# A change to a kernel

A Trainium2 kernel in raw Bass. Each change is traced through the code before it is run; then its result is given, and at the end why.

## The inputs

From the reference program:

~~~python
D_MODEL = 1024
BATCH = 1
SEQ = 1024
DEPTH = 2
MIX_WIDTH = D_MODEL
A_WIDTH = MIX_WIDTH // 2
B_WIDTH = MIX_WIDTH - A_WIDTH
A_HEADS = 4
A_V_HEAD = A_WIDTH // A_HEADS
A_QK_HEAD = A_V_HEAD // 2
B_HEAD = 64
B_Q_HEADS = B_WIDTH // B_HEAD
B_KV_HEADS = 2
B_REP = B_Q_HEADS // B_KV_HEADS
GRID_W = 64
ROPE_THETA = 10000.0
NUM_BUCKETS = 32
MAX_DISTANCE = 128
Q_BLOCK = 128
EPS = 1e-6
SPLIT_SIZES = [A_WIDTH, A_WIDTH, A_WIDTH, A_WIDTH,
               B_WIDTH, B_KV_HEADS * B_HEAD, B_KV_HEADS * B_HEAD, B_WIDTH]
IN_COLS = sum(SPLIT_SIZES)
SPLIT_POINTS = [int(v) for v in np.cumsum(SPLIT_SIZES)[:-1]]
D_MIX = D_MODEL
A_WIDTH_2 = D_MIX // 2
A_GROUPS = 8
A_GDIM = A_WIDTH_2 // A_GROUPS
CHUNK = 128
B_HEADS = 8
HEAD_DIM = (D_MIX - A_WIDTH_2) // B_HEADS
B_WIDTH_2 = B_HEADS * HEAD_DIM
IDX_HEADS = 8
IDX_DIM = HEAD_DIM
TOPK_MAX = 256
LN_EPS = 1e-5
ALPHA = (2.0 * DEPTH) ** 0.25
BETA = (8.0 * DEPTH) ** -0.25
D_IN = sum(SPLITS)
_drawn_inputs = setup_inputs
def setup_inputs(seed=0):
    out = dict(first_inputs(seed))
    for name, value in second_inputs(seed + 1).items():
        if name != "x":
            out[name + "_2"] = value
    return out
def setup_inputs(seed=0):
    import zlib
    import numpy as np
    out = dict(_drawn_inputs(seed))
    spreads = {}
    factors = {'q_norm_g': 8.0,
     'k_norm_g': 8.0,
     'v_norm_g_2': 31.692,
     'v_norm_b_2': 29.407,
     'b_spatial_2': 8.0}
    for name, (base, spread) in spreads.items():
        noise = np.random.default_rng([zlib.crc32(name.encode()), seed]).standard_normal(out[name].shape)
        drawn = base * np.exp(spread * noise) if base else spread * noise
        out[name] = __import__('jax').numpy.asarray(drawn.astype(out[name].dtype))
    for name, factor in factors.items():
        out[name] = (out[name] * factor).astype(out[name].dtype)
    return out
~~~

## The kernel

This version passes the check below. Parts that the changes do not touch are left out, as marked.

~~~python
import math
from contextlib import ExitStack
import numpy as np
import concourse.bass as bass
from concourse import mybir
ALU = mybir.AluOpType
ACT = mybir.ActivationFunctionType
F32 = mybir.dt.float32
F32R = mybir.dt.float32r
I32 = mybir.dt.int32
BF16 = mybir.dt.bfloat16
AX = mybir.AxisListType.X
P = 128
BANK = 512
D = 1024
S = 1024
T = S // P
K = D // P
HALF = S // BANK
DEPTH = 2
HD = 64
A_HEADS = 4
B_HEADS = 8
NUM_BUCKETS = 32
NREL = 2 * S - 1
EPS = 1e-6
LN_EPS = 1e-5
THETA = 10000.0
TOPK = 256
# ... lines 30 to 32 left out
def unique(name):
    _named[name] = _named.get(name, 0) + 1
    return name if _named[name] == 1 else f"{name}_{_named[name]}"
# ... lines 36 to 39 left out
        self.block = self.ctx.enter_context(self.nc.Block())
        return self
    def sem(self, name):
        s = self.nc.alloc_semaphore(unique(name))
        self.sems.append(s)
        return s
# ... lines 46 to 53 left out
                def _(sp):
                    for s in used:
                        sp.sem_clear(s)
# ... lines 57 to 60 left out
        self.eng, self.sem, self.n = eng, sem, 0
# ... lines 62 to 66 left out
    rows = S // HD
    row = np.repeat(np.arange(rows, dtype=np.float32), 64)
# ... lines 69 to 92 left out
def build(nc, a, out):
    with ExitStack() as ctx:
        def sb(name, shape, dt=F32, c=ctx):
            return c.enter_context(nc.sbuf_tensor(unique(name), shape, dt))
        ps = ctx.enter_context(nc.psum_tensor("ps", [P, 8, BANK], F32))
        ident = sb("ident", [P, P])
# ... lines 99 to 101 left out
        bias_rows = nc.dram_tensor("bias_rows", [A_HEADS, 2 * S], F32, kind="Internal")
        bias_tiles = nc.dram_tensor("bias_tiles", [A_HEADS * P, 2 * S - P], F32, kind="Internal").ap()
        env = dict(bias_tiles=bias_tiles, ps=ps, ident=ident, ones_mean=ones_mean, nhalf=nhalf, sb=sb, xcur=xcur,
                   bias_rows=bias_rows)
# ... lines 106 to 108 left out
        env.update(cond=sb("cond", [P, K]), rope2=sb("rope2", [P, T, 2, HD]))
# ... lines 110 to 115 left out
            def _(sp):
                sp.dma_start(out, xcur).then_inc(done, 16)
                sp.wait_ge(done, 16)
# ... lines 119 to 122 left out
        rows = c.enter_context(nc.sbuf_tensor("rows", [A_HEADS, 2 * S], F32))
        ps, ident = env["ps"], env["ident"]
# ... lines 125 to 140 left out
            def _(pool):
                nc.gpsimd.memset(ident[:, :], 0.0).then_inc(zeroed, 1)
                nc.gpsimd.memset(env["ones_mean"][:, :], 1.0 / P)
                nc.gpsimd.memset(env["nhalf"][:, :], -0.5)
                pool.wait_ge(zeroed, 1)
                nc.gpsimd.affine_select(out=ident[:, :], in_=ident[:, :], compare_op=ALU.not_equal, fill=1.0,
                                        base=0, pattern=[[-1, P]], channel_multiplier=1)
            @ph.block.tensor
            def _(pe):
                pe.wait_ge(loaded, 32)
                for n in range(4):
                    nc.tensor.matmul(ps[0:A_HEADS, n, :], relb[:, :], onehot[:, n * BANK:(n + 1) * BANK],
                                     start=True, stop=True).then_inc(mult, 1)
            @ph.block.vector
            def _(dve):
                for n in range(4):
                    dve.wait_ge(mult, n + 1)
                    nc.vector.tensor_copy(rows[:, n * BANK:(n + 1) * BANK], ps[0:A_HEADS, n, :]).then_inc(copied, 1)
def norm_phase(nc, env, gain_cols, bias_cols, hh, hl, centred, eps):
    ps, ident, nhalf = env["ps"], env["ident"], env["nhalf"]
    with ExitStack() as c:
        def sb(name, shape, dt=F32):
            return c.enter_context(nc.sbuf_tensor(unique(name), shape, dt))
# ... lines 164 to 167 left out
        st = sb("n_st", [P, T, 2, 6])
# ... lines 169 to 171 left out
        with Phase(nc) as ph:
# ... lines 173 to 177 left out
            Q = T // 2
            @ph.block.sync
            def _(sp):
                for t in range(T):
                    sp.dma_start(xt[:, t, :], env["xcur"][t * P:(t + 1) * P, :]).then_inc(x_in[t], 16)
            @ph.block.gpsimd
            def _(pool):
                for h in range(2):
                    pool.wait_ge(var_ready, h + 1)
                    nc.gpsimd.tensor_tensor(rstd[:, h * Q:(h + 1) * Q], var[:, h * Q:(h + 1) * Q],
                                            nhalf[:, 0:1].broadcast_to([P, Q]), ALU.pow).then_inc(rstd_ready, 1)
# ... lines 189 to 249 left out
def project_phase(nc, env, src_h, src_l, groups, split_src=None, vector_work=None):
    ps = env["ps"]
# ... lines 252 to 255 left out
        def sb(name, shape, dt=F32):
            return c.enter_context(nc.sbuf_tensor(unique(name), shape, dt))
# ... lines 258 to 263 left out
        for g, (_, n, kind, _) in enumerate(groups):
# ... lines 265 to 287 left out
            def _(sp):
                for ch in range(C):
                    g, k = divmod(ch, K)
                    if ch >= R:
                        sp.wait_ge(lo_done, ch - R + 1)
                    w, n = groups[g][0], groups[g][1]
                    sp.dma_start(raw[:, ch % R, 0:n], w(k)).then_inc(w_in[ch % R], 16)
# ... lines 295 to 415 left out
def rope_phase(nc, env, items, cos_sin, gain_rows, eps, interleaved=True):
    normed = gain_rows is not None
    split = "(n two)" if interleaved else "(two n)"
    with ExitStack() as c:
        def sb(name, shape, dt=F32):
            return c.enter_context(nc.sbuf_tensor(unique(name), shape, dt))
# ... lines 422 to 435 left out
            def _(act):
                for u, (t, j) in enumerate(units if normed else []):
                    n = items[j][1] * HD
                    if u >= 2:
                        act.wait_ge(summed, u - 1)
                    nc.scalar.activation(sq[:, u % 2, 0:n], items[j][0][:, t, 0:n], ACT.Square).then_inc(squared, 1)
            @ph.block.gpsimd
            def _(pool):
                if normed:
                    pool.wait_ge(summed, len(units) + 1)
                    nc.gpsimd.tensor_tensor(rstd[:, :, :].rearrange("p t h -> p (t h)"),
                                            ss[:, :, :].rearrange("p t h -> p (t h)"),
                                            env["nhalf"][:, 0:1].broadcast_to([P, T * nh]), ALU.pow).then_inc(powed, 1)
# ... lines 449 to 491 left out
def attend_phase(nc, env, tag, stacks, heads, values, dv, maps, bias=None, load_bias=None, causal=False,
                 finish=None):
    ps, ident = env["ps"], env["ident"]
    Z = len(stacks)
    QB = 4
    NSB = len(heads) * 2
    keys = lambda qb: (qb + 1) * P if causal else S
    tiles = lambda s: QB * (s + 1) if causal else T
# ... lines 500 to 503 left out
    with ExitStack() as c:
        def sb(name, shape, dt=F32):
            return c.enter_context(nc.sbuf_tensor(unique(tag + name), shape, dt))
        pr = sb("prob", [P, 2, maps, S])
        at = sb("attn", [P, 2, QB, S])
        stg = at[:, 0, 0:3, :].rearrange("p z (t c) -> p z t c", c=2 * HD)
        SLOTS = 4 if merged else 2
        ath = sb("attn_t_hi", [P, SLOTS, BANK], F32R)
        atl = sb("attn_t_lo", [P, SLOTS, BANK], F32R)
        nm = sb("neg_max", [P, 2, 2])
        sums = sb("sums", [P, 2, 2])
        rr = sb("recip", [P, 2, 2])
# ... lines 516 to 518 left out
        with Phase(nc) as ph:
# ... lines 520 to 535 left out
            def halves(z):
                v = stg[:, z % 3, :, :].rearrange("p t (two d) -> p t two d", two=2)
                return v
# ... lines 539 to 541 left out
            def _(sp):
                if load_bias is not None:
                    load_bias(sp).then_inc(bias_in, 16)
# ... lines 545 to 556 left out
            def query_tile(b):
                return QB * (b // QB % 2) + b % QB
# ... lines 559 to 633 left out
            def _(dve):
# ... lines 635 to 713 left out
                def finish_dve_a(n):
# ... lines 715 to 725 left out
                    else:
                        dve.wait_ge(mean_done, n + 1)
                        nc.vector.tensor_scalar(var4[:, :], ps[:, 7, 0:QB], finish["eps"], None,
                                                ALU.add).then_inc(var_done, 1)
                def finish_dve_b(n):
# ... lines 731 to 734 left out
                    ins.then_inc(diag_done, 1)
# ... lines 736 to 744 left out
            def _(pool):
                if not merged:
                    for n in range(NSB):
                        pool.wait_ge(var_done, n + 1)
                        nc.gpsimd.tensor_tensor(var4[:, :], var4[:, :], env["nhalf"][:, 0:1].broadcast_to([P, QB]),
                                                ALU.pow).then_inc(pow_done, 1)
            @ph.block.tensor
            def _(pe):
                for z, (_, _, kind) in enumerate(stacks):
# ... lines 754 to 760 left out
                    for t in range(T):
                        mm = nc.tensor.transpose(ps[:, 2 * (z % 4) + t // 4, (t % 4) * P:(t % 4 + 1) * P],
                                                 stg[:, z % 3, t, :], ident[:, :])
                    mm.then_inc(turned, 1)
                pe.wait_ge(ev_act, Z)
                pe.wait_ge(ev_dve, Z)
                pe.wait_ge(v_lo, 1)
                free = exped if bias is None else shifted
                def turn(n, j):
                    kk = first_tile[n] + j
                    pe.wait_ge(at_done, QB * (n + 1))
                    if kk >= 2:
                        pe.wait_ge(tl_done, kk - 1)
                    for i in range(tile_cols(n, j), QB):
                        mm = nc.tensor.transpose(ps[:, 4 + kk % 2, i * P:(i + 1) * P],
                                                 at[:, n % 2, i, j * P:(j + 1) * P], ident[:, :])
                    mm.then_inc(t_done, 1)
                def product(n, j):
                    kk = first_tile[n] + j
                    lo = tile_cols(n, j) * P
                    pe.wait_ge(tl_done, kk + 1)
                    if j == 0 and merged and n >= 2:
                        pe.wait_ge(tail_done, n - 1)
                    if j == 0 and not merged and n >= 1:
                        pe.wait_ge(o_read, n)
# ... lines 786 to 790 left out
                    for e, (lhs, rhs) in enumerate(terms):
                        mm = nc.tensor.matmul(ps[:, 6 + (n % 2 if merged else 0), lo:], lhs, rhs, start=(j == 0 and e == 0),
                                              stop=(j == sb_tiles[n] - 1 and e == len(terms) - 1))
                    mm.then_inc(pv_done, 1)
                def scores(b):
                    qb = query_tile(b)
                    kn = keys(qb)
                    for m in range(maps):
# ... lines 799 to 802 left out
                        for k0 in range(0, kn, BANK):
# ... lines 804 to 807 left out
                            mm = nc.tensor.matmul(o, lhs, kll[:, k0:k0 + w], start=False, stop=True)
                        mm.then_inc(sc_done, 1)
                def run(g):
                    n, i = divmod(g, QB)
                    if g == 0:
                        scores(0)
                    if i == 0 and g + 1 < NB:
                        scores(g + 1)
                    for sbk, j in tiles_of(g):
                        turn(sbk, j)
                    if i > 0 and merged and g + 1 < NB:
                        scores(g + 1)
                    for sbk, j in tiles_of(g - 1):
                        product(sbk, j)
                    if i > 0 and not merged and g + 1 < NB:
                        scores(g + 1)
                    if not merged and i == 2 and 0 <= n - 2 < NSB:
                        pe.wait_ge(o_sq_done, n - 1)
                        if n >= 3:
                            pe.wait_ge(tail_done, n - 2)
                        for q in range(QB):
                            mm = nc.tensor.matmul(ps[:, 7, q:q + 1], osq[:, q * P:(q + 1) * P],
                                                  env["ones_mean"][:, 0:1], start=True, stop=True)
                        mm.then_inc(mean_done, 1)
                    if not merged and i == 3 and 0 <= n - 2 < NSB:
                        pe.wait_ge(diag_done, n - 1)
# ... lines 834 to 839 stand in the diff
            return c.enter_context(nc.sbuf_tensor(unique(name), shape, dt))
        xt = sb("f_x", [P, T, D])
        sq = sb("f_sq", [P, 2, D])
        ss = sb("f_ss", [P, T])
        rstd = sb("f_rstd", [P, T])
        with Phase(nc) as ph:
            x_in = ph.sems_of("x_in", T)
            squared, var_done, pow_done, own, row_done, stored, gain_in = [ph.sem(n) for n in (
# ... lines 848 to 858 left out
            def _(act):
                for t in range(T):
                    if t >= 2:
                        act.wait_ge(squared, t - 1)
                    nc.scalar.activation(sq[:, t % 2, :], y[:, t, :], ACT.Square,
                                         accum_out=ss[:, t:t + 1]).then_inc(squared, 1)
            @ph.block.gpsimd
            def _(pool):
                pool.wait_ge(var_done, 1)
                nc.gpsimd.tensor_tensor(rstd[:, :], ss[:, :], env["nhalf"][:, 0:1].broadcast_to([P, T]), ALU.pow).then_inc(pow_done, 1)
            @ph.block.vector
            def _(dve):
# ... lines 871 to 873 left out
                nc.vector.tensor_scalar(ss[:, :], ss[:, :], 1.0 / D, eps, ALU.mult, ALU.add).then_inc(var_done, 1)
                dve.wait_ge(pow_done, 1)
                for t in range(T):
# ... lines 877 to 879 left out
                    nc.vector.tensor_tensor(xt[:, t, :], xt[:, t, :], y[:, t, :], ALU.add).then_inc(row_done, 1)
def first_layer(nc, a, env, l):
    with ExitStack() as outer:
        def sb(name, shape, dt=F32, c=outer):
            return c.enter_context(nc.sbuf_tensor(unique(name), shape, dt))
# ... lines 885 to 892 left out
        with Phase(nc) as ph:
            loaded, own, dot, exped = [ph.sem(n) for n in ("loaded", "own", "dot", "exped")]
            def row(name):
                return a[name][l].rearrange("(o n) -> o n", o=1)
            @ph.block.sync
            def _(sp):
# ... lines 899 to 904 left out
                sp.dma_start(consts[:, :], bcast_rows(row("layer_constants"))).then_inc(loaded, 16)
                sp.dma_start(qk_gain[:, 0, :], bcast_rows(row("q_norm_g"))).then_inc(loaded, 16)
                sp.dma_start(qk_gain[:, 1, :], bcast_rows(row("k_norm_g"))).then_inc(loaded, 16)
            @ph.block.scalar
            def _(act):
                act.wait_ge(dot, 1)
                nc.scalar.activation(small[:, 2:4], small[:, 0:2], ACT.Exp).then_inc(exped, 1)
            @ph.block.vector
            def _(dve):
# ... lines 914 to 917 left out
                nc.vector.reduce_sum(small[:, 0:2], lam_sc[:, :, :], AX).then_inc(dot, 1)
                dve.wait_ge(exped, 1)
# ... lines 920 to 922 left out
        with ExitStack() as hs:
            hh = hs.enter_context(nc.sbuf_tensor(unique("hh"), [P, K, S], F32R, side="right"))
            hl = hs.enter_context(nc.sbuf_tensor(unique("hl"), [P, K, S], F32R, side="right"))
            norm_phase(nc, env, g_cols, None, hh, hl, False, EPS)
            y = sb("y1", [P, K, S])
            inner = outer.enter_context(ExitStack())
            bq = sb("bq", [P, T, 512], c=inner)
            bkv = sb("bkv", [P, T, 256], c=inner)
# ... lines 931 to 944 left out
        with ExitStack() as hs:
            st = sb("a_stack", [P, 6, S], F32R, c=hs)
            vv = sb("a_values", [P, 2, T, P], F32R, c=hs)
            bias_t = sb("a_bias", [P, 2 * S - P], c=hs)
            with nc.Fori(0, A_HEADS) as h:
                stacks, head = [], []
                for m in range(2):
                    col = bass.ds(h * P + m * HD, HD)
                    q, k_hi, k_lo = st[:, 3 * m, :], st[:, 3 * m + 1, :], st[:, 3 * m + 2, :]
                    stacks += [(aq[:, :, col], q, "hl"), (ak[:, :, col], k_hi, "hh"), (ak[:, :, col], k_lo, "ll")]
                    head.append((q, k_hi, k_lo))
                def load_bias(sp):
                    return sp.dma_start(bias_t[:, :], env["bias_tiles"][bass.ds(h * P, P), :])
                attend_phase(nc, env, "a_", stacks, [head],
                             (av[:, :, bass.ds(h * P, P)], vv[:, 0, :, :], vv[:, 1, :, :]), P, 2,
                             bias=lambda qb: bias_t[:, (T - 1 - qb) * P:(T - 1 - qb) * P + S],
                             load_bias=load_bias,
                             finish=dict(neg_lam=neg_lam, eps=EPS, gain=g_sub[:, 1:2],
                                         y=lambda _, s: y[:, bass.ds(h, 1), s * BANK:(s + 1) * BANK].rearrange(
                                             "p o n -> p (o n)")))
        qs.close()
        cs = sb("cos_sin_t", [P, T, 2, HD], c=inner)
        with Phase(nc) as ph:
            loaded = ph.sem("loaded")
            @ph.block.sync
            def _(sp):
                for e in range(2):
# ... lines 972 to 990 stand in the diff
            yh = sb("yh", [P, K, S], F32R, c=os_)
            yl = sb("yl", [P, K, S], F32R, c=os_)
            def w(c0, n):
                return lambda k: a["w_out"][l, k * P:(k + 1) * P, c0:c0 + n]
            project_phase(nc, env, yh, yl, [
                (w(0, 512), 512, "tok", lambda t: yo[:, t, 0:512]),
                (w(512, 512), 512, "tok", lambda t: yo[:, t, 512:1024])], split_src=y)
        gain = sb("post_gain", [P, D])
        residual_phase(nc, env, yo, gain, EPS, a["post_norm_g"][l].rearrange("(o n) -> o n", o=1))
def positions_phase(nc, a, env):
# ... lines 1001 to 1006 left out
    H = HD // 2
    with ExitStack() as c:
        def sb(name, shape, dt=F32):
            return c.enter_context(nc.sbuf_tensor(unique(name), shape, dt))
        pi = sb("pos_int", [P, T], I32)
# ... lines 1012 to 1019 left out
        with Phase(nc) as ph:
            loaded, own, reduced, waved = [ph.sem(n) for n in ("loaded", "own", "reduced", "waved")]
            @ph.block.sync
            def _(sp):
                with nc.allow_non_contiguous_dma(reason="rows to columns"):
                    sp.dma_start(pi[:, :], a["positions_2"].rearrange("o (t p) -> p (o t)", p=P)).then_inc(loaded, 16)
                    sp.dma_start(cin[:, :], a["c_2"].rearrange("o (k p) -> p (o k)", p=P)).then_inc(loaded, 16)
                sp.dma_start(freq[:, :], bcast_rows(a["inv_freq"])).then_inc(loaded, 16)
            @ph.block.scalar
            def _(act):
                act.wait_ge(loaded, 48)
                nc.scalar.activation(cth[:, :], cin[:, :], ACT.Tanh, scale=0.5).then_inc(waved, 1)
                for e in range(2):
                    act.wait_ge(reduced, e + 1)
                    nc.scalar.activation(trig[:, e, :, :], red[:, e, :, :], ACT.Sin).then_inc(waved, 1)
# ... lines 1035 to 1058 left out
def modulation_phase(nc, a, env, l, shift, scale, gate):
    ps, ident = env["ps"], env["ident"]
    G = 3 * D // BANK
    with ExitStack() as c:
        def sb(name, shape, dt=F32):
            return c.enter_context(nc.sbuf_tensor(unique(name), shape, dt))
# ... lines 1065 to 1068 left out
        with Phase(nc) as ph:
            w_in = ph.sems_of("ada_in", 4)
            b_in, cond_done, summed, added, turned = [ph.sem(n) for n in
                                                      ("b_in", "cond_done", "summed", "added", "turned")]
            @ph.block.sync
            def _(sp):
                for k in range(K):
                    if k >= 4:
                        sp.wait_ge(summed, k - 3)
                    sp.dma_start(wa[:, k % 4, :], a["w_ada_2"][l, k * P:(k + 1) * P, :]).then_inc(w_in[k % 4], 16)
                sp.dma_start(ba[:, :], bcast_rows(a["b_ada_2"][l].rearrange("(o n) -> o n", o=1))).then_inc(b_in, 16)
            @ph.block.tensor
            def _(pe):
                pe.wait_ge(cond_done, 1)
                for k in range(K):
# ... lines 1084 to 1087 left out
                    mm.then_inc(summed, 1)
                pe.wait_ge(added, G)
                for q in range(4):
# ... lines 1091 to 1093 left out
                    mm.then_inc(turned, 1)
# ... lines 1095 to 1111 left out
def select_keys(nc, dve, own, masks, mask_at, work, picks, tallies):
    FIRST = TOPK // P
    NB = T - FIRST
    KEEP, PREFIX, TRIAL = 0, 1, 2
    COUNT, SIGN, NEED = 0, 1, 2
    sides = [(FIRST, FIRST + 2, FIRST + 5), (FIRST + 1, FIRST + 3, FIRST + 4)]
    order = [qb for side in sides for qb in side]
# ... lines 1119 to 1123 left out
    def scores(qb):
        return masks[:, mask_at(qb):mask_at(qb + 1)]
# ... lines 1126 to 1135 left out
    turn = [0]
# ... lines 1137 to 1188 left out
    for qb in order:
# ... lines 1190 to 1193 left out
    for qb in order:
        n = (qb + 1) * P
        equal, rank = work[:, 0, 0:n], work[:, 1, 0:n]
# ... lines 1197 to 1206 left out
def index_phase(nc, env, q_idx, k_idx, q_st, masks, mask_at):
    ps, ident = env["ps"], env["ident"]
    FIRST = TOPK // P
    LOW = -3.0e38
    Z = B_HEADS + 2
    with ExitStack() as c:
        def sb(name, shape, dt=F32):
            return c.enter_context(nc.sbuf_tensor(unique(name), shape, dt))
        room = sb("i_room", [P, 3, S])
        stg = room[:, 0:3, :].rearrange("p z (t c) -> p z t c", c=2 * HD)
# ... lines 1217 to 1226 left out
            def halves(z):
                return stg[:, z % 3, :, :].rearrange("p t (two d) -> p t two d", two=2)
            def source(z):
                return k_idx[:, :, 0:HD] if z < 2 else q_idx[:, :, (z - 2) * HD:(z - 1) * HD]
            def twice(z):
                return source(z).unsqueeze(2).broadcast_to([P, T, 2, HD])
# ... lines 1233 to 1324 left out
def spatial_phase(nc, a, env, l, v, u_t, y):
    ps, ident = env["ps"], env["ident"]
    W = 512
    G = 8
    with ExitStack() as c:
        def sb(name, shape, dt=F32):
            return c.enter_context(nc.sbuf_tensor(unique(name), shape, dt))
# ... lines 1332 to 1335 left out
        st = sb("s_st", [P, T, 6])
# ... lines 1337 to 1339 left out
        with Phase(nc) as ph:
# ... lines 1341 to 1345 left out
            def _(sp):
                sp.dma_start(ws[:, :, :], a["w_spatial_2"][l].rearrange("g t s -> t g s")).then_inc(loaded, 16)
                sp.dma_start(bs[:, :, :].rearrange("p g t -> p (g t)"),
                             bcast_rows(a["b_spatial_2"][l].rearrange("(o g) t -> o (g t)", o=1))).then_inc(loaded, 16)
                for e, name in enumerate(("v_norm_g_2", "v_norm_b_2")):
                    sp.dma_start(gb[:, e, :], bcast_rows(a[name][l].rearrange("(o n) -> o n", o=1))).then_inc(loaded, 16)
            @ph.block.scalar
            def _(act):
                for b in range(2):
                    act.wait_ge(turned, b + 1)
                    nc.scalar.activation(wt[:, 4 * b:4 * b + 4, :].rearrange("p g t -> p (g t)"), ps[:, b, :],
                                         ACT.Copy).then_inc(copied, 1)
# ... lines 1358 to 1366 left out
            def _(dve):
# ... lines 1368 to 1379 left out
                for n, (p, h) in enumerate(units):
                    dve.wait_ge(mixed, n + 1)
                    for e in range(2):
                        rows = slice(e * HD, (e + 1) * HD)
                        bias = bs[rows, 2 * p + e, :].unsqueeze(1).broadcast_to([HD, 4, P])
                        nc.vector.tensor_tensor(
                            tmp[rows, n % 2, :].rearrange("p (c t) -> p c t", t=P),
                            ps[rows, 2 + 2 * (n % 3) + e, :].rearrange("p (c t) -> p c t", t=P), bias,
                            ALU.add).then_inc(taken, 1)
# ... lines 1389 to 1394 left out
            def _(pe):
                pe.wait_ge(loaded, 64)
                for b in range(2):
                    for j in range(4):
                        mm = nc.tensor.transpose(ps[:, b, j * P:(j + 1) * P], ws[:, 4 * b + j, :], ident[:, :])
                    mm.then_inc(turned, 1)
                pe.wait_ge(masked, 1)
                pe.wait_ge(normed, T)
                for n, (p, h) in enumerate(units):
# ... lines 1404 to 1410 left out
                    mm.then_inc(mixed, 1)
def close_phase(nc, a, env, l, y, gate):
    with ExitStack() as c:
        def sb(name, shape, dt=F32):
            return c.enter_context(nc.sbuf_tensor(unique(name), shape, dt))
        xt = sb("c_x", [P, T, D])
        gb = sb("c_gain", [P, 2, D])
        st = sb("c_st", [P, T, 2, 6])
        mv = sb("c_mv", [P, T, 2])
        var = sb("c_var", [P, T])
        with Phase(nc) as ph:
            x_in = ph.sems_of("x_in", T)
            gain_in, own, var_done, pow_done, row_done, stored = [ph.sem(n) for n in (
# ... lines 1424 to 1435 left out
            def _(pool):
                pool.wait_ge(var_done, 1)
                nc.gpsimd.tensor_tensor(var[:, :], var[:, :], env["nhalf"][:, 0:1].broadcast_to([P, T]),
                                        ALU.pow).then_inc(pow_done, 1)
            @ph.block.vector
            def _(dve):
# ... lines 1442 to 1449 left out
                nc.vector.tensor_scalar(var[:, :], mv[:, :, 1], LN_EPS, None, ALU.add).then_inc(var_done, 1)
                dve.wait_ge(gain_in, 32)
                dve.wait_ge(pow_done, 1)
                for t in range(T):
# ... lines 1454 to 1456 left out
                    nc.vector.tensor_tensor(y[:, t, :], y[:, t, :], gb[:, 1, :], ALU.add).then_inc(row_done, 1)
def second_layer(nc, a, env, l):
    with ExitStack() as outer:
        def sb(name, shape, dt=F32, c=outer):
            return c.enter_context(nc.sbuf_tensor(unique(name), shape, dt))
        gate = sb("gate2", [P, D])
        shift = sb("shift", [P, K])
        scale = sb("scale", [P, K])
        modulation_phase(nc, a, env, l, shift, scale, gate)
        def mask_at(qb):
            return P * qb * (qb + 1) // 2
        with ExitStack() as hs:
            hh = hs.enter_context(nc.sbuf_tensor(unique("hh"), [P, K, S], F32R, side="right"))
            hl = hs.enter_context(nc.sbuf_tensor(unique("hl"), [P, K, S], F32R, side="right"))
            norm_phase(nc, env, scale, shift, hh, hl, True, LN_EPS)
            y_at = nc.sbuf_base
            y = sb("y2", [P, K, S])
            q_st = nc.alloc_sbuf_tensor_at(unique("i_queries"), [P, B_HEADS, S], F32R, offset=-(-y_at // 32) * 32)
            inner = outer.enter_context(ExitStack())
            q = sb("q2", [P, T, 512], c=inner)
            kv = sb("kv2", [P, T, 2 * HD], c=inner)
            masks = sb("masks", [P, mask_at(T)], c=inner)
            def w(c0, n):
                return lambda k: a["w_in_2"][l, k * P:(k + 1) * P, c0:c0 + n]
            with ExitStack() as xs:
                q_idx = sb("q_idx", [P, T, 512], c=xs)
                k_idx = sb("k_idx", [P, T, HD + B_HEADS], c=xs)
                project_phase(nc, env, hh, hl, [
                    (w(2688, 512), 512, "tok", lambda t: q_idx[:, t, :]),
# ... lines 1486 to 1496 stand in the diff
                (w(512, 512), 512, "tok", lambda t: v[:, t, :]),
                (w(0, 512), 512, "feat", lambda f, h: u_t[:, f, h * BANK:(h + 1) * BANK]),
                (w(1536, 512), 512, "tok", lambda t: q[:, t, :]),
                (w(2048, 128), 128, "tok", lambda t: kv[:, t, :])],
# ... lines 1501 to 1519 stand in the diff
            yh = sb("yh", [P, K, S], F32R, c=os_)
            yl = sb("yl", [P, K, S], F32R, c=os_)
            def w(c0, n):
                return lambda k: a["w_out_2"][l, k * P:(k + 1) * P, c0:c0 + n]
            project_phase(nc, env, yh, yl, [
                (w(0, 512), 512, "tok", lambda t: yo[:, t, 0:512]),
                (w(512, 512), 512, "tok", lambda t: yo[:, t, 512:1024])], split_src=y)
# ... lines 1527 to 1551 left out
~~~

## The check

Each version is built for the chip and then run in the instruction-level simulator with its race detector on. The run must end, and the outputs must be finite and agree with the reference within bounds. A version can fail by a data race, a semaphore race, a deadlock, NaN or inf, wrong values, a read of memory that it has not written, or a refusal by the build. The simulator fills memory that was never written with NaN and refuses most reads of bytes that still belong to an earlier tile.

## Change 1, to the kernel above

~~~diff
--- before.py
+++ after.py
@@ -834,6 +834,314 @@
                         nc.tensor.matmul(ps[:, 7, :], env["ones_mean"][:, :], osq[:, :], start=True,
                                          stop=True).then_inc(spread, 1)
                 blocks(run)
+def heads_phase(nc, env, tag, groups, heads, y_of, bias=None):
+    causal = bias is not None
+    ps, ident = env["ps"], env["ident"]
+    QB, RING, SLOTS, NS = 4, 10, 4, 4
+    H = len(heads)
+    NB, NSB = T * H, 2 * H
+    group = [gi for _, gi in heads]
+    first_of = {gi: group.index(gi) for gi in range(len(groups))}
+    def query_tile(g):
+        return g % T
+    def keys(g):
+        return (query_tile(g) + 1) * P if causal else S
+    def tiles(n):
+        return QB * (n % 2 + 1) if causal else T
+    def tile_lo(n, j):
+        return max(0, j - QB * (n % 2)) * P if causal else 0
+    stacks = []
+    for h, (_, gi) in enumerate(heads):
+        lead = -4 if h == 0 else T * (h - 1) + 1
+        if first_of[gi] == h:
+            stacks.append((("k", gi, "hh"), lead))
+            stacks.append((("k", gi, "ll"), lead + 1))
+            lead += 2
+        stacks.append((("q", h, "hl"), lead))
+    Z = len(stacks)
+    START = -5
+    END = NB + 11
+    plan = {g: [] for g in range(START, END + 1)}
+    for z, (_, at) in enumerate(stacks):
+        plan[at].append(("stack", z, 0))
+        plan[at if at < 0 else at + 1].append(("stack", z, 1))
+    for n in range(NSB):
+        per = tiles(n) // QB
+        for j in range(tiles(n)):
+            plan[QB * n + 5 + j // per].append(("attn", n, j))
+    order = [e for g in range(START, END + 1) for e in plan[g]]
+    number = {e: i for i, e in enumerate(order)}
+    attn = [e for e in order if e[0] == "attn"]
+    rank = {e: i for i, e in enumerate(attn)}
+    moved = {}
+    for side in range(2):
+        for i, e in enumerate([e for e in order if e[0] == "stack" and e[2] == side]):
+            moved[e] = i + 1
+    hi_rank, lo_rank = {}, {}
+    for z, ((_, _, kind), _) in enumerate(stacks):
+        if kind in ("hh", "hl"):
+            hi_rank[z] = len(hi_rank) + 1
+        if kind in ("ll", "hl"):
+            lo_rank[z] = len(lo_rank) + 1
+    staged_at = {}
+    for z, (_, at) in enumerate(stacks):
+        staged_at.setdefault(at - 1, []).append(z)
+    last_tile = [number["attn", n, tiles(n) - 1] + 1 for n in range(NSB)]
+    last_rank = [rank["attn", n, tiles(n) - 1] + 1 for n in range(NSB)]
+    with ExitStack() as c:
+        def sb(name, shape, dt=F32):
+            return c.enter_context(nc.sbuf_tensor(unique(tag + name), shape, dt))
+        stk = sb("stack", [P, Z, S], F32R)
+        vv = sb("values", [P, len(groups), T, P], F32R)
+        pr = sb("prob", [P, RING, S])
+        stg = sb("stage", [P, 3, T, 2 * HD])
+        ath = sb("attn_t_hi", [P, SLOTS, BANK], F32R)
+        atl = sb("attn_t_lo", [P, SLOTS, BANK], F32R)
+        nm = sb("neg_max", [P, NS])
+        sums = sb("sums", [P, NS])
+        rr = sb("recip", [P, NS])
+        o_hi = sb("o_hi", [P, BANK])
+        o_lo = sb("o_lo", [P, BANK])
+        where = {}
+        for z, ((what, i, kind), _) in enumerate(stacks):
+            where[what, i, kind] = stk[:, z, :]
+        with Phase(nc) as ph:
+            (stg_hi, stg_lo, turned, stk_act, stk_dve, v_hi, v_lo, scored, shifted, exped, recip, normed, th_done,
+             tl_done, pv_done, o_read, o_sum, y_done) = [ph.sem(tag + n) for n in (
+                 "stg_hi", "stg_lo", "turned", "stk_act", "stk_dve", "v_hi", "v_lo", "scored", "shifted", "exped",
+                 "recip", "normed", "th_done", "tl_done", "pv_done", "o_read", "o_sum", "y_done")]
+            def source(z):
+                what, i, _ = stacks[z][0]
+                return groups[i][0] if what == "k" else heads[i][0]
+            def halves(z):
+                return stg[:, z % 3, :, :].rearrange("p t (two d) -> p t two d", two=2)
+            def twice(z):
+                return source(z).unsqueeze(2).broadcast_to([P, T, 2, HD])
+            def bank(e):
+                return 4 + number[e] % 3
+            def score_view(g):
+                pair = 2 * (g % 2)
+                kn = keys(g)
+                if kn > BANK:
+                    return ps[:, pair:pair + 2, 0:kn // 2]
+                return ps[:, pair, 0:kn]
+            def row_view(row, g):
+                kn = keys(g)
+                return row.rearrange("p (b n) -> p b n", b=2) if kn > BANK else row
+            def prob(g):
+                return pr[:, g % RING, 0:keys(g)]
+            def prob_free(eng, g):
+                if g >= RING:
+                    eng.wait_ge(turned, last_tile[(g - RING) // QB])
+            @ph.block.scalar
+            def _(act):
+                def stage(z):
+                    kind = stacks[z][0][2]
+                    if kind == "ll":
+                        return
+                    if z >= 3:
+                        act.wait_ge(turned, number["stack", z - 3, 1] + 1)
+                    if kind == "hh":
+                        ins = nc.scalar.activation(halves(z).bitcast(F32R), twice(z), ACT.Copy)
+                    else:
+                        ins = nc.scalar.activation(halves(z)[:, :, 0, :].bitcast(F32R), source(z), ACT.Copy,
+                                                   scale=HD ** -0.5)
+                    ins.then_inc(stg_hi, 1)
+                def take(e):
+                    if e[0] == "stack":
+                        if e[2] == 0:
+                            act.wait_ge(turned, number[e] + 1)
+                            nc.scalar.activation(stk[:, e[1], 0:BANK], ps[:, bank(e), :], ACT.Copy).then_inc(stk_act, 1)
+                        return
+                    kk, lo = rank[e], tile_lo(e[1], e[2])
+                    act.wait_ge(turned, number[e] + 1)
+                    if kk >= SLOTS:
+                        act.wait_ge(pv_done, kk - SLOTS + 1)
+                    nc.scalar.activation(ath[:, kk % SLOTS, lo:], ps[:, bank(e), lo:], ACT.Copy).then_inc(th_done, 1)
+                def close(n):
+                    rows = slice((n // 2 % 2) * HD, (n // 2 % 2 + 1) * HD)
+                    act.wait_ge(pv_done, last_rank[n])
+                    if n >= 1:
+                        act.wait_ge(o_sum, n)
+                    nc.scalar.activation(o_hi[rows, :], ps[0:HD, 7, :], ACT.Copy).then_inc(o_read, 1)
+                    if n >= 1:
+                        act.wait_ge(y_done, n)
+                    nc.scalar.activation(o_lo[rows, :], ps[HD:2 * HD, 7, :], ACT.Copy).then_inc(o_read, 1)
+                def exponent(g):
+                    act.wait_ge(shifted, g + 1)
+                    if g >= NS:
+                        act.wait_ge(recip, g - NS + 1)
+                    if causal:
+                        src, sign = prob(g), -1.0
+                    else:
+                        prob_free(act, g)
+                        src, sign = row_view_flat(g), 1.0
+                    nc.scalar.activation(prob(g), src, ACT.Exp, bias=nm[:, g % NS:g % NS + 1], scale=sign,
+                                         accum_out=sums[:, g % NS:g % NS + 1]).then_inc(exped, 1)
+                def row_view_flat(g):
+                    pair = 2 * (g % 2)
+                    return ps[:, pair:pair + 2, :].rearrange("p b n -> p (b n)")
+                for g in range(START, END + 1):
+                    for e in plan.get(g - 1, []):
+                        take(e)
+                    n = (g - 10) // QB
+                    if (g - 10) % QB == 0 and 0 <= n < NSB:
+                        close(n)
+                    if 0 <= g < NB:
+                        exponent(g)
+                    for z in staged_at.get(g, []):
+                        stage(z)
+                    if 1 <= g <= len(groups):
+                        nc.scalar.activation(vv[:, g - 1, :, 0:HD], groups[g - 1][1], ACT.Copy).then_inc(v_hi, 1)
+            @ph.block.vector
+            def _(dve):
+                def stage(z):
+                    kind = stacks[z][0][2]
+                    if kind == "hl":
+                        dve.wait_ge(stg_hi, hi_rank[z])
+                        nc.vector.scalar_tensor_tensor(halves(z)[:, :, 1, :], source(z), HD ** -0.5,
+                                                       halves(z)[:, :, 0, :], ALU.mult,
+                                                       ALU.subtract).then_inc(stg_lo, 1)
+                    elif kind == "ll":
+                        if z >= 3:
+                            dve.wait_ge(turned, number["stack", z - 3, 1] + 1)
+                        dve.wait_ge(stg_hi, hi_rank[z - 1])
+                        nc.vector.tensor_tensor(halves(z), twice(z), halves(z - 1), ALU.subtract).then_inc(stg_lo, 1)
+                def take(e):
+                    if e[0] == "stack":
+                        if e[2] == 1:
+                            dve.wait_ge(turned, number[e] + 1)
+                            nc.vector.tensor_copy(stk[:, e[1], BANK:], ps[:, bank(e), :]).then_inc(stk_dve, 1)
+                        return
+                    kk, lo = rank[e], tile_lo(e[1], e[2])
+                    dve.wait_ge(th_done, kk + 1)
+                    if kk >= SLOTS:
+                        dve.wait_ge(pv_done, kk - SLOTS + 1)
+                    nc.vector.tensor_tensor(atl[:, kk % SLOTS, lo:], ps[:, bank(e), lo:],
+                                            ath[:, kk % SLOTS, lo:].bitcast(F32), ALU.subtract).then_inc(tl_done, 1)
+                def shift(g):
+                    dve.wait_ge(scored, g + 1)
+                    if g >= NS:
+                        dve.wait_ge(exped, g - NS + 1)
+                    out = nm[:, g % NS:g % NS + 1]
+                    if causal:
+                        prob_free(dve, g)
+                        nc.vector.tensor_tensor_reduce(out=row_view(prob(g), g), in0=score_view(g),
+                                                       in1=row_view(bias(query_tile(g)), g), scale=-1.0,
+                                                       scalar=3.0e38, op0=ALU.add, op1=ALU.min,
+                                                       accum_out=out).then_inc(shifted, 1)
+                    else:
+                        pair = 2 * (g % 2)
+                        nc.vector.tensor_reduce(out, ps[:, pair:pair + 2, :].rearrange("p b n -> p (b n)"), AX,
+                                                ALU.max, negate=True).then_inc(shifted, 1)
+                def invert(g):
+                    dve.wait_ge(exped, g + 1)
+                    if g >= NS:
+                        dve.wait_ge(normed, g - NS + 1)
+                    nc.vector.reciprocal(rr[:, g % NS:g % NS + 1], sums[:, g % NS:g % NS + 1]).then_inc(recip, 1)
+                for g in range(START, END + 1):
+                    if 0 <= g < NB:
+                        shift(g)
+                    if 1 <= g <= NB:
+                        invert(g - 1)
+                    for e in plan.get(g - 1, []):
+                        take(e)
+                    for z in staged_at.get(g, []):
+                        stage(z)
+                    if 1 <= g <= len(groups):
+                        dve.wait_ge(v_hi, g)
+                        nc.vector.tensor_tensor(vv[:, g - 1, :, HD:], groups[g - 1][1],
+                                                vv[:, g - 1, :, 0:HD].bitcast(F32), ALU.subtract).then_inc(v_lo, 1)
+            @ph.block.gpsimd
+            def _(pool):
+                def close(n):
+                    h = n // 2
+                    rows = slice((h % 2) * HD, (h % 2 + 1) * HD)
+                    pool.wait_ge(o_read, 2 * n + 2)
+                    pool.wait_ge(normed, min(QB * n + 10, NB))
+                    nc.gpsimd.tensor_tensor(o_lo[rows, :], o_lo[rows, :], o_hi[rows, :], ALU.add).then_inc(o_sum, 1)
+                    pool.wait_ge(o_sum, n + 1)
+                    y = y_of(h, n % 2)
+                    nc.gpsimd.tensor_tensor(y, y, o_lo[rows, :], ALU.mult).then_inc(y_done, 1)
+                    pool.wait_ge(y_done, n + 1)
+                for g in range(START, END + 1):
+                    if 1 <= g <= NB:
+                        b = g - 1
+                        pool.wait_ge(recip, b + 1)
+                        nc.gpsimd.tensor_scalar(prob(b), prob(b), rr[:, b % NS:b % NS + 1], 0.5, ALU.mult,
+                                                ALU.mult).then_inc(normed, 1)
+                    n = (g - 10) // QB
+                    if (g - 10) % QB == 0 and 0 <= n < NSB:
+                        close(n)
+            @ph.block.tensor
+            def _(pe):
+                def bank_free(e):
+                    i = number[e]
+                    if i < 3:
+                        return
+                    before = order[i - 3]
+                    if before[0] == "stack":
+                        pe.wait_ge(stk_dve if before[2] else stk_act, moved[before])
+                    else:
+                        pe.wait_ge(tl_done, rank[before] + 1)
+                def turn(e):
+                    bank_free(e)
+                    if e[0] == "stack":
+                        z, side = e[1], e[2]
+                        if side == 0:
+                            if stacks[z][0][2] == "hh":
+                                pe.wait_ge(stg_hi, hi_rank[z])
+                            else:
+                                pe.wait_ge(stg_lo, lo_rank[z])
+                        for i in range(QB):
+                            mm = nc.tensor.transpose(ps[:, bank(e), i * P:(i + 1) * P], stg[:, z % 3, QB * side + i, :],
+                                                     ident[:, :])
+                    else:
+                        _, n, j = e
+                        if j == 0:
+                            pe.wait_ge(normed, QB * (n + 1))
+                        for i in range(tile_lo(n, j) // P, QB):
+                            mm = nc.tensor.transpose(ps[:, bank(e), i * P:(i + 1) * P],
+                                                     pr[:, (QB * n + i) % RING, j * P:(j + 1) * P], ident[:, :])
+                    mm.then_inc(turned, 1)
+                def product(e):
+                    if e[0] == "stack":
+                        return
+                    _, n, j = e
+                    kk, lo = rank[e], tile_lo(n, j)
+                    pe.wait_ge(tl_done, kk + 1)
+                    v = vv[:, group[n // 2], j, :]
+                    if kk == 0 or (j == 0 and group[n // 2] != group[(n - 1) // 2]):
+                        pe.wait_ge(v_lo, group[n // 2] + 1)
+                    if j == 0 and n >= 1:
+                        pe.wait_ge(o_read, 2 * n)
+                    nc.tensor.matmul(ps[:, 7, lo:], v, ath[:, kk % SLOTS, lo:], start=(j == 0), stop=False)
+                    nc.tensor.matmul(ps[:, 7, lo:], v, atl[:, kk % SLOTS, lo:], start=False,
+                                     stop=(j == tiles(n) - 1)).then_inc(pv_done, 1)
+                def scores(g):
+                    h, qb = divmod(g, T)
+                    if qb == 0:
+                        z = max(i for i, (s, _) in enumerate(stacks) if s == ("q", h, "hl"))
+                        pe.wait_ge(stk_act, moved["stack", z, 0])
+                        pe.wait_ge(stk_dve, moved["stack", z, 1])
+                    if g >= 2:
+                        pe.wait_ge(shifted if causal else exped, g - 1)
+                    q = where["q", h, "hl"][:, qb * P:(qb + 1) * P]
+                    kn = keys(g)
+                    w = BANK if not causal else kn // 2 if kn > BANK else max(kn, 2 * P)
+                    for b in range(2 if kn > BANK else 1):
+                        o = ps[:, 2 * (g % 2) + b, 0:w]
+                        cols = slice(b * w, (b + 1) * w)
+                        nc.tensor.matmul(o, q, where["k", group[h], "hh"][:, cols], start=True, stop=False)
+                        mm = nc.tensor.matmul(o, q, where["k", group[h], "ll"][:, cols], start=False, stop=True)
+                    mm.then_inc(scored, 1)
+                for g in range(START, END + 1):
+                    if 0 <= g + 1 < NB:
+                        scores(g + 1)
+                    for e in plan.get(g - 2, []):
+                        product(e)
+                    for e in plan[g]:
+                        turn(e)
 def residual_phase(nc, env, y, gain_row, eps, gain_dram):
     with ExitStack() as c:
         def sb(name, shape, dt=F32):
@@ -972,19 +1280,10 @@
                     sp.dma_start(cs[:, :, e, :], a["cos_sin"][e].rearrange("(t p) d -> p t d", p=P)).then_inc(loaded, 16)
                 sp.wait_ge(loaded, 32)
         rope_phase(nc, env, [(bq, 8, 0), (bkv, 2, 1)], cs, qk_gain, EPS)
-        with ExitStack() as hs:
-            st = sb("b_stack", [P, 6, S], F32R, c=hs)
-            vv = sb("b_values", [P, T, P], F32R, c=hs)
-            with nc.Fori(0, 2) as g:
-                kcol = bass.ds(g * HD, HD)
-                stacks = [(bkv[:, :, kcol], st[:, 0, :], "hh"), (bkv[:, :, kcol], st[:, 1, :], "ll")]
-                heads = []
-                for r in range(4):
-                    stacks.append((bq[:, :, bass.ds(g * 4 * HD + r * HD, HD)], st[:, 2 + r, :], "hl"))
-                    heads.append([(st[:, 2 + r, :], st[:, 0, :], st[:, 1, :])])
-                attend_phase(nc, env, "b_", stacks, heads, (bkv[:, :, bass.ds(P + g * HD, HD)], vv, None), HD, 1,
-                             finish=dict(y=lambda r, s: y[(r % 2) * HD:(r % 2 + 1) * HD, bass.ds(4 + 2 * g + r // 2, 1),
-                                                          s * BANK:(s + 1) * BANK].rearrange("p o n -> p (o n)")))
+        heads_phase(nc, env, "b_", [(bkv[:, :, i * HD:(i + 1) * HD], bkv[:, :, P + i * HD:P + (i + 1) * HD])
+                                    for i in range(2)],
+                    [(bq[:, :, h * HD:(h + 1) * HD], h // 4) for h in range(B_HEADS)],
+                    lambda h, half: y[(h % 2) * HD:(h % 2 + 1) * HD, 4 + h // 2, half * BANK:(half + 1) * BANK])
         inner.close()
         yo = sb("yo", [P, T, D])
         with ExitStack() as os_:
@@ -1486,11 +1785,12 @@
                     (w(3200, 72), 72, "tok", lambda t: k_idx[:, t, :])])
                 rope_phase(nc, env, [(q_idx, 8, 0), (k_idx, 1, 0)], env["rope2"], None, 0.0, interleaved=False)
                 index_phase(nc, env, q_idx, k_idx, q_st, masks, mask_at)
-            u_t = sb("u_t", [P, 4, S], c=inner)
-            v = sb("v2", [P, T, 512], c=inner)
-            work = sb("select_rows", [P, 2, S], c=inner)
-            picks = sb("select_bits", [P, 3, T - TOPK // P], I32, c=inner)
-            tallies = sb("select_counts", [P, 3, T - TOPK // P], c=inner)
+            late = outer.enter_context(ExitStack())
+            u_t = sb("u_t", [P, 4, S], c=late)
+            v = sb("v2", [P, T, 512], c=late)
+            work = sb("select_rows", [P, 2, S], c=late)
+            picks = sb("select_bits", [P, 3, T - TOPK // P], I32, c=late)
+            tallies = sb("select_counts", [P, 3, T - TOPK // P], c=late)
             project_phase(nc, env, hh, hl, [
                 (w(2176, 512), 512, "gate", lambda f, h: y[:, 4 + f, h * BANK:(h + 1) * BANK]),
                 (w(1024, 512), 512, "gate", lambda f, h: y[:, f, h * BANK:(h + 1) * BANK]),
@@ -1501,19 +1801,11 @@
                 vector_work=lambda dve, own: select_keys(nc, dve, own, masks, mask_at, work, picks, tallies))
         rope_phase(nc, env, [(q, 8, 0), (kv, 1, 0)], env["rope2"], None, 0.0, interleaved=False)
         spatial_phase(nc, a, env, l, v, u_t, y)
-        with ExitStack() as hs:
-            st = sb("x_stack", [P, 6, S], F32R, c=hs)
-            vv = sb("x_values", [P, T, P], F32R, c=hs)
-            with nc.Fori(0, 2) as g:
-                stacks = [(kv[:, :, 0:HD], st[:, 0, :], "hh"), (kv[:, :, 0:HD], st[:, 1, :], "ll")]
-                heads = []
-                for r in range(4):
-                    stacks.append((q[:, :, bass.ds(g * 4 * HD + r * HD, HD)], st[:, 2 + r, :], "hl"))
-                    heads.append([(st[:, 2 + r, :], st[:, 0, :], st[:, 1, :])])
-                attend_phase(nc, env, "x_", stacks, heads, (kv[:, :, HD:2 * HD], vv, None), HD, 1,
-                             bias=lambda qb: masks[:, mask_at(qb):mask_at(qb + 1)], causal=True,
-                             finish=dict(y=lambda r, s: y[(r % 2) * HD:(r % 2 + 1) * HD, bass.ds(4 + 2 * g + r // 2, 1),
-                                                          s * BANK:(s + 1) * BANK].rearrange("p o n -> p (o n)")))
+        late.close()
+        heads_phase(nc, env, "x_", [(kv[:, :, 0:HD], kv[:, :, HD:2 * HD])],
+                    [(q[:, :, h * HD:(h + 1) * HD], 0) for h in range(B_HEADS)],
+                    lambda h, half: y[(h % 2) * HD:(h % 2 + 1) * HD, 4 + h // 2, half * BANK:(half + 1) * BANK],
+                    bias=lambda qb: masks[:, mask_at(qb):mask_at(qb + 1)])
         inner.close()
         yo = sb("yo2", [P, T, D])
         with ExitStack() as os_:
~~~

### Trace

1. The diff, hunk by hunk.
 - Hunk 1 adds `heads_phase`: SBUF `stk`, `vv`, `pr` (ring of 10), `stg` (3), `ath`/`atl` (4), `nm`/`sums`/`rr` (4), `o_hi`/`o_lo`; PSUM banks 0-3 scores, 4-6 transposes, 7 output; 18 semaphores.
 - Hunk 2 replaces the `Fori` attention of the first layer by a call with 2 groups, 8 heads, not causal.
 - Hunk 3 moves `u_t, v, work, picks, tallies` from `inner` to a new stack `late`.
 - Hunk 4 closes `late`, then calls `heads_phase` with 1 group, causal.

2. Plan, non-causal. Head 0: lead -4, k hh at -4, k ll at -3, q at -2. Head h>0: lead 8(h-1)+1; head 1 q at 1, head 4 k at 25, 26, q at 27. Z = 2·2+8 = 12. Side 1 of a stack goes to `at` when negative, else `at+1`. `staged_at` is at-1: -5, -4, -3, 0, and so on. START = -5, END = 75. Attention tile (n,j), per = 2, at 4n+5+j//2; the last is n=15, j=7 at 68. All keys exist.

3. Space, non-causal. Per partition: stk 12·4096 = 49152; vv 2·8·128·4 = 8192; pr 10·4096 = 40960; stg 3·8·128·4 = 12288; ath+atl 16384; o_hi+o_lo 4096; small 48. Sum 131120. Held outside: y1 32768, bq 16384, bkv 8192, cs 4096, ident and ones 1024, and small items, about 63 KiB. Total is about 191 KiB against roughly 208 KiB. `qs.close()` precedes it. The gains are unprinted, so an exact total cannot be formed. Causal: Z = 10, stk 40960, vv 4096: 118832. Outside: y2 32768, q 16384, kv 4096, masks 36·128·4 = 18432, gate 4096, rope2, ident: about 79 KiB, total about 195 KiB. hh/hl sit on the right side; the stack `hs` has ended before `rope_phase`. `q_st` is placed at y2's address and is used only before y is written.

4. Stack nesting in hunk 3. `late` is entered on `outer` after `inner`; `late.close()` frees the last allocations, then `inner.close()`. `outer` later closes both again, empty. LIFO order holds. `v` and `u_t` are last used in `spatial_phase`; that precedes the close.

5. Staging. ACT at g=-5 stages z=0 (hh) into stg 0, increments stg_hi to 1. DVE at g=-4 stages z=1 (ll): waits stg_hi ≥ 1, reads halves(0), writes stg 1. ACT at g=-3 stages z=2 (hl) half 0, DVE subtracts: q·s - hi, the low part. In "hl" the q stack holds hi on partitions 0-63 and lo on 64-127; k hh holds hi on both, ll lo on both, so the sum is (qh+ql)(kh+kl). z=3 overwrites stg 0: ACT waits turned for ("stack",0,1). But DVE also read halves(0) for z=1. Is that read ordered before ACT's write? ACT stage(3) occurs at g=0 after exponent(0), which waits shifted ≥ 1; DVE shift(0) follows its z=1 stage on an in-order queue, and scored 1 requires stack 1 turned, hence stg_lo. Closed. For group 1 k, z=6 (hh: stacks 0,1,2,3,4,5 then k hh = 6, ll = 7, q = 8): z=9 overwrites slot 0 at g = 32 (head 5 q at 33), far behind. DVE writes of slot (z-3) for ll wait on turned. Does the hl DVE write need more? It waits stg_hi, itself after turned.

6. ACT source read of `twice(z)` under bitcast output: halves(z).bitcast(F32R) is rounding. DVE's halves(z)[:,:,1,:] is written as F32 and not F32R, and ll likewise; then the transpose in F32 and an evacuation into F32R stk rounds. Values fine. The out tensor `stk` F32R written by ACT/DVE is what fp32r matmul needs.

7. Bank recycling. Bank = 4+number%3. `bank_free` waits for the order[i-3] consumer: stack side 0 → stk_act, moved; side 1 → stk_dve; attention → tl_done rank+1. ath reads by ACT precede tl_done through th_done. A bank is read by ACT (th) then DVE (tl), ordered by th_done. Product of rank kk waits tl_done kk+1, covers ath. ath slot reuse waits pv_done kk-3; the DVE read of ath kk-4 is before pv. Closed.

8. Deadlock across banks: PE turns all plan[g] in its turn; consumers take plan[g-1] at loop g. Can PE need more than 3 ahead? At g, plan[g] holds 2 attention tiles plus up to stack sides. At g=9: stack for head 2 side 0 (at 9), attention (1,0),(1,1): g=4+5=9: 3 entries. g=10: side 1 plus 2 attention tiles: 3. At g=25..28 with group change: k hh at 25, ll at 26, q at 27: plan[25] = side0 z6, 2 attn = 3; plan[26] = z6 side1, z7 side0, 2 attn = 4 entries. The fourth entry needs order[i-3], the first of the same plan[26], to be consumed. PE at g=26 waits stk_dve for (z6,1); DVE takes plan[26] at loop 27, after shift(27), waiting scored 28. PE issues scores(27) at loop 26 before turn: scored ≥ 28 available. DVE also does invert(26), needing exped 27, normed 23. ACT exponent(26) needs shifted 27. DVE shift(27) is waiting exped ≥ 24, and scores(27) waits exped 26. DVE then takes z6 side 1 at loop 27, first in plan[26]. Order of plan[26]: stacks appended by z: z6 side 1 (from at+1), then z7 side 0, then attn. Good. Fourth entry is attn j=3-type, before it is z6 side1 on DVE: ready. Before that, z7 side 0 needs stg_lo from DVE stage at g=25: fine. Plan[27]: z7 side1, z8 side0, 2 attn, same. Products: turn of attention entries waits tl_done of earlier ones at plan[25]; taken at DVE loop 26, slots need pv_done kk-3.

9. PV slot coupling. PE product at loop g covers plan[g-2]; turn at g covers plan[g]. Attention rate 2 per step, SLOTS 4. DVE take of plan[g-1] at loop g needs pv_done for rank 4 lower, i.e. plan[g-3], product at PE loop g-1. PE turning at loop g-1 comes after. PE at loop 26 turning needs DVE loop 27 take of z6 side 1 only, which is behind DVE loop 26 takes of plan[25], needing pv of plan[23], PE loop 25. Closed. Causal: tiles(n) is 4 or 8, per 1 or 2, ranks 1-2 per step, entries at most 4 at g=1: z 3 at 1 (no attn before 5). Head 2 adds one side at 9 and one at 10. Fine: 3 entries. Rank 4 lower then lies at or before plan[g-3]; with 2 per step, same.

10. Start, negative steps: g=-4: plan has z0 both sides; -3: z1; -2: z2. scores(0) at PE loop -1 waits stk_act moved(z2,0)=3; ACT loop -1 takes plan[-2]. Fine. PE loop -2 turn z2 side 1 with number 5 waits order[2] = (z1,0), taken by ACT loop -2. Fine.

11. ACT/PE cycle: ACT loop g: take plan[g-1] waits turned. PE loop g-1 turn attn (n,0) at 4n+5 = g' waits normed 4n+4 = g'-1. Pool normed for b at loop b+1 needs recip, DVE loop b+1 ≤ g'-1. Fine. close(n) at g=4n+10: pv_done last_rank; last tile at plan[4n+8], product at PE loop 4n+10. PE at loop 4n+10 first issues scores(4n+11), waiting exped ≥ 4n+10, i.e. exponent(4n+9), ACT loop 4n+9. Good. Causal even n ends at plan[4n+8] too (per=1). Then product(n+1,0) at plan[4n+9], PE loop 4n+11, waits o_read 2(n+1): ACT second o_read waits y_done n, Pool close(n-1) at loop 4n+6, fine.

12. pr ring, non-causal: exponent(g) for g≥10 waits turned for last tile of block (g-10)//4. g=10: n=0, last at plan[8]. Fine; g=14: n=1, plan[12]. g=13: n=0. Is slot g-10 always covered? Yes, the same block. The Pool normalization is before turned. Causal: DVE `prob_free` then ACT in place. ACT exponent(g) reads prob(g) written by DVE via shifted. Good. Cycle: exponent(10) at ACT loop 10 after close(0), which waits PE loop 10; PE loop 10's scores(11) waits exped 10. Fine. Causal: shift(10) waits plan[8] turned. Fine.

13. sums slots: exponent(g) waits recip g-3; invert(g) waits normed g-3 for rr. nm: shift(g) waits exped g-3. Score banks: g uses pair 2(g%2); scores(g) waits exped or shifted ≥ g-1, the tile g-2 done. Causal tensor_tensor_reduce with sign: scale -1 on (score+mask), min gives -max; exp(-1·x + nm): x = -(s+m), so s+m-max. Good. `accum_out=sums`, scale 0.5 ×: prob times rr times 0.5. Is y carrying a factor such as tanh gate (1+tanh)/2? Gate kind yields y; the old finish code for values lies in unprinted lines 559-744, so the factor cannot be checked there.

14. Causal score width: kn = 640: w = 320, b stride 320, two banks; score_view ps[:, pair:pair+2, 0:320], row_view b=2 n=320 matches. kn=128: w=256 reads k columns 0-255, view 0:128. q[...] legal. Mask beyond causal: masks row for qb. Masked large negative; fine. Turned tile: `tile_lo(n,j)`: n odd, j=5: lo=128, i from 1: query tile 5 includes key tile 5. Good. ath columns lo: only. PSUM product start only at j=0 with lo 0, full width. n even j=3 lo 384. Good. Tail bytes of ring slots above keys are never read.

15. PV: v holds hi in columns 0-63, lo in 64-127, output rows 0-63 hi part, 64-127 lo; the sum is attn·v. Close: o_hi[rows] from ps[0:64], rows maybe 64-127; partition-shifted ACT copies with starts 0 and 64. Is o_hi reuse ordered? ACT writes o_hi rows for n after o_sum ≥ n; o_lo after y_done ≥ n. Pool adds within the same rows. Pool operands share starts. y's slice is partition (h%2)*64, matching rows. Pool access of PSUM: none. y previously written in an earlier phase; both halves separately. Pool `normed` wait min(4n+10, 64) at loop 4n+10: normed incremented for b=4n+9, already issued; fine.

16. Semaphore races: `recip`, `normed`, `th_done` each have one incrementing engine. `o_read` and `y_done` too. Counts: last_tile up to 24+128 = 152, exact per PE order. `turned` single. Does ACT's v_hi group: g=1..groups; PE waits v_lo at kk==0, loop 7. Group 1 v at g=2; n=8 start waits v_lo 2. Good. Exponent's accum on ACT: recip after exped. Causal DVE `nm` read by ACT via shifted. DVE vv lo reads vv hi with wait v_hi. Does `take` on DVE of stk collide with PE scores reading stk? Separate z slices. Scores only wait for q stacks; k stacks come earlier in moved order: k moved ranks lower. Good for head 4: z=8 after 6, 7.

17. Score deadline: head 1 scores(8) at PE loop 7; q at plan 1, 2. Head 4 scores(32) at loop 31; z8 side 1 at 28. Stage ACT z=8 at g=26, waits turned ("stack",5,1), done long before. z7 stage at DVE g=25 needs stg_hi of z6 at ACT g=24. Fine.

18. 18 semaphores, freed by Phase. GpSimd `tensor_scalar` in place on pr with pointer scalar rr is an SBUF op. The DVE `scalar_tensor_tensor` mixes F32. Weighing: every slot reuse closes. The riskiest new access is the two-step bank recycling at g=26, closed by `pe.wait_ge(stk_dve if before[2] else stk_act, moved[before])` with scores(27) issued before it. The 0.5 factor and the exact space stay as residual risk. The forecast is a pass.

Verdict before the run: it passes the check (chance of passing: 77 in 100).

### Result

The version passed the check. It also gave the right result on a Trainium2 chip.

## Why change 1 passed

A near version deadlocked:

~~~text
DeadlockException: Deadlock detected!
simulate(): machine quiescent with 38 timeline(s) still parked — deadlock:
  core 0 I-4163: parked on SemWait { wait: SyncWait { sync_type: semaphore, id: 186, ant_name: Some("b_pv_done"), wait_mode: sem_ge_imm, wait_value: Some(40), wait_reg: None }, receive_overhead_ns: 4 }
  core 0 I-4955: parked on SemWait { wait: SyncWait { sync_type: semaphore, id: 172, ant_name: Some("b_stg_hi"), wait_mode: sem_ge_imm, wait_value: Some(7), wait_reg: None }, receive_overhead_ns: 7 }
[cut]
~~~

From that version to this one:

~~~diff
--- before.py
+++ after.py
@@ -1137,10 +1137,10 @@
                     mm.then_inc(scored, 1)
                 for g in range(START, END + 1):
-                    for e in plan[g]:
-                        turn(e)
                     if 0 <= g + 1 < NB:
                         scores(g + 1)
                     for e in plan.get(g - 2, []):
                         product(e)
+                    for e in plan[g]:
+                        turn(e)
 def residual_phase(nc, env, y, gain_row, eps, gain_dram):
     with ExitStack() as c:
~~~

The first of the two tightest places is the non-causal call at g=26 (`plan[27]` holds four entries as well). `plan[26]` holds four entries (z6 side 1, z7 side 0, two attention tiles) for three banks, so the fourth `turn` waits in `bank_free` for `stk_dve` from the first. The vector engine copies that one only in its loop 27, behind `stage(8)` of loop 26 and behind `shift(27)`.

In the near version `turn` ran first in the tensor loop. The message shows a wait for `b_stg_hi` at 7, which is `hi_rank` of z8, so likely the vector engine in `stage(8)`. It also shows `b_pv_done` at 40, which is `last_rank[4]`, so likely the scalar engine in `close(4)`, placed before its own `stage(8)`. `pv_done` 40 comes from the second tile of `plan[24]`, multiplied in tensor loop 26 after the turns. So PE waits for DVE, DVE for ACT, ACT for PE. `shift(27)` would close a second cycle, since it needs `scores(27)` of the same tensor loop.

Here `scores(g + 1)` and `for e in plan.get(g - 2, []): product(e)` stand before `for e in plan[g]: turn(e)`, so both are issued before PE can block in that `turn`. The rule, in-order issue per engine plus counted waits, comes from the code. The message confirms the two ends; PE's own wait is in the cut part.

The trace in hindsight. Step 8 decided it: it found the four entries, the fourth's dependence on the first, and `scores(27)` issued ahead. Step 11 placed the `close` product in PE loop 4n+10, and step 18 ranked this place as the riskiest. No step joined `close(4)` and `stage(8)` into one chain, though steps 11 and 17 hold the pieces.

Step 9 is false: "entries at most 4 at g=1". In the causal call `plan[1]` holds one entry, and no causal step holds more than three.

Step 13's doubt about 0.5 rested on left-out lines; step 3's outside space was partly estimated. The result settles both.

To carry over. When a software-pipelined schedule shares a small bank ring, find the step with more entries than banks and follow the blocked turn through every engine's earlier waits. Check that each score and product they need is issued before that turn.
